# A change to a kernel

A Trainium2 kernel in Tile. Each change is traced through the code before it is run; then its result is given, and at the end why.

## The inputs

From the reference program:

~~~python
D_MODEL = 1024
BATCH = 1
SEQ = 1024
DEPTH = 2
HEAD_DIM = 64
GRID_W = 64
Q_BLOCK = 128
ROPE_THETA = 10000.0
EPS = 1e-6
FORGET_FLOOR = 1e-6
A_HEADS = 6
A_KV_HEADS = 2
B_HEADS = 6
B_QK_DIM = HEAD_DIM // 2
C_HEADS = 4
C_KEY_DIM = 64
C_VAL_DIM = 64
C_CHUNK = 64
A_WIDTH = A_HEADS * HEAD_DIM
B_WIDTH = B_HEADS * HEAD_DIM
C_WIDTH = C_HEADS * C_VAL_DIM
MIX_WIDTH = A_WIDTH + B_WIDTH + C_WIDTH
IN_SIZES = [A_HEADS * HEAD_DIM, A_KV_HEADS * HEAD_DIM, A_KV_HEADS * HEAD_DIM,
            B_HEADS * 2 * B_QK_DIM, B_HEADS * 2 * B_QK_DIM, B_HEADS * HEAD_DIM,
            C_HEADS * C_KEY_DIM, C_HEADS * C_KEY_DIM, C_HEADS * C_KEY_DIM,
            C_HEADS * C_VAL_DIM, C_HEADS * C_VAL_DIM]
IN_TOTAL = sum(IN_SIZES)
D_FF = 4 * D_MODEL
kernel_name = "hymba_style_bidir_hybrid_encoder"
_first_inputs = setup_inputs
_narrow_inputs = setup_inputs
~~~

The reference program's inputs, by name, type and shape:

~~~text
x: float32 [1, 1024, 1024]
c: float32 [1, 1024]
w_mod: float32 [2, 1024, 6144]
b_mod: float32 [2, 6144]
w_in: float32 [2, 1024, 3072]
a_qk_norm: float32 [2, 2, 64]
diff_lambda: float32 [2, 4, 32]
diff_subln: float32 [2, 64]
hgrn_lower_bounds: float32 [2, 256]
hgrn_norm: float32 [2, 64]
w_out: float32 [2, 1024, 1024]
w_ff1: float32 [2, 1024, 4096]
w_ff2: float32 [2, 4096, 1024]
final_norm: float32 [1024]
~~~

## The kernel

This version passes the check below. Parts that the changes do not touch are left out, as marked.

~~~python
import math
from contextlib import ExitStack
import numpy as np
import concourse.bass as bass
import concourse.tile as tile
from concourse import mybir
from concourse._compat import with_exitstack
F32 = mybir.dt.float32
F32R = mybir.dt.float32r
I32 = mybir.dt.int32
AF = mybir.ActivationFunctionType
ALU = mybir.AluOpType
AX = mybir.AxisListType
PSUM = bass.MemoryType.PSUM
DRAM = bass.MemoryType.DRAM
P = 128
D = 1024
S = 1024
KT = D // P
HALF = 512
NFF = 4 * D // P
DEPTH = 2
EPS = 1e-6
FORGET_FLOOR = 1e-6
TINY = 1e-37
CH = 128
NCH = S // CH
LEVELS = (128, 64, 32, 16)
MID = 8
QSCALE = 2.0 ** -24
CSEQ = "fofsffosffsf"
XAT, SAT = 4, 7
NIN = 4
MB = 9
LH = 8
OPRE = 6
DEFER = (False, False)
MODAUX = 0
MACT = ()
OPN = (((0, 3, 6), False, (1, 3, 5)), ((), False, ()))
TAILW = 256
LAG = 99
NEARLY = 2
FINPE = ()
ONPE = ()
LOPOOL = ((), ())
START1 = (True, (0, 2, 4, 6), False)
NIP = ()
ZB = 0
FORD = "xawn"
HP = {"C": 1000, "in": 1000, "post": 1000, "start": 3000, "start1": 1200}
ORDER = """b0 m lm v0 m B00 v1 bk1 m bq1 m bk2 B10 bq2 B20 ak lb m aq0 aq1
aq2 m ff m fb A00 A10 m ci A20 cq0 cg0 cq1 cg1 A21 C A01 A11 B01 B21 B11"""
RAWA = 1
BPOOL = ((1, 1, 1), (1, 1, 1))
MWB = 2
STB = 2
QSTB, KSTB, PB, PTB, T2B, WB, NB, RAWF, WFB = 4, 2, 3, 6, 6, 3, 3, 2, 4
NLEV = len(LEVELS)
SWAP16 = [(i + 16) % 32 for i in range(32)]
T_AQ, T_AK, T_BQ, T_BK, T_CQ, T_CG = 0, 3, 4, 7, 10, 12
G_V0, G_V1, G_FF, G_FB, G_CI = 0, 1, 2, 3, 4
def rope_tables():
    inv = np.float32(10000.0) ** (-np.arange(0, 32, 2, dtype=np.float32) / np.float32(32))
    t = np.arange(S)
    row = (t // 64).astype(np.float32)[:, None] * inv[None, :]
    col = (t % 64).astype(np.float32)[:, None] * inv[None, :]
    one = t.astype(np.float32)[:, None] * inv[None, :]
    out = np.zeros((4, P, S), np.float32)
    for p in range(P):
        sgn = np.float32(-1.0 if (p % 32) < 16 else 1.0)
        a = (row if (p % 64) < 32 else col)[:, p % 16]
        b = one[:, p % 16]
        out[0, p], out[1, p] = np.cos(a), sgn * np.sin(a)
        out[2, p], out[3, p] = np.cos(b), sgn * np.sin(b)
    return out
def halves(L):
    u = np.arange(CH)
    first = u % L < L // 2
    return u[first], u[~first]
def scan_tables():
    r = np.arange(CH)
    kcols, qcols = [], []
    m = np.zeros((2, CH, NLEV + 2, CH), np.float32)
    for i, L in enumerate(LEVELS):
        for u in range(CH):
            bd = (u // L) * L + L // 2
            if u >= bd:
                m[0, (r >= bd) & (r <= u), i, u] = 1
                m[1, (r >= bd) & (r < u), i, u] = 1
            else:
                m[0, (r > u) & (r < bd), i, u] = 1
                m[1, (r >= u) & (r < bd), i, u] = 1
    for u in range(CH):
        bd = (u // MID) * MID + MID // 2
        if u >= bd:
            m[0, (r >= bd) & (r <= u), NLEV, u] = 1
            m[1, (r >= bd) & (r < u), NLEV, u] = -1
        else:
            m[0, (r > u) & (r < bd), NLEV, u] = -1
            m[1, (r >= u) & (r < bd), NLEV, u] = 1
        m[0, r <= u, NLEV + 1, u] = 1
        m[1, r >= u, NLEV + 1, u] = 1
    eye = np.eye(CH, dtype=np.float32)
    scm, sck = [], []
    for d in range(2):
        hv = [halves(L) for L in LEVELS]
        kc = [m[d, :, i, hv[i][d]].T for i in range(NLEV)]
        qc = [m[d, :, i, hv[i][1 - d]].T for i in range(NLEV)]
        scm.append(np.concatenate(kc + [-m[d, :, NLEV]] + qc + [m[d, :, NLEV], m[d, :, NLEV + 1]], 1))
        sck.append(np.concatenate([eye[:, hv[i][d]] for i in range(NLEV)] + [eye], 1))
    tri = np.stack([(r[:, None] > r[None, :]), (r[:, None] < r[None, :])]).astype(np.float32)
    lev = np.zeros((CH, NLEV + 2, CH), np.int32)
    for i, L in enumerate(LEVELS):
        lev[:, i, :] = (r[:, None] // L == r[None, :] // L) & (r[:, None] // (L // 2) != r[None, :] // (L // 2))
    lev[:, NLEV, :] = (r[:, None] // MID == r[None, :] // MID) & (r[:, None] > r[None, :])
    lev[:, NLEV + 1, :] = r[:, None] == r[None, :]
    return np.stack(scm), np.stack(sck), tri, lev
def const_arrays():
    ident = np.eye(P, dtype=np.float32)
    ones = np.ones((P, P), np.float32)
    b = np.arange(P) // 64
    bones = (b[:, None] == b[None, :]).astype(np.float32)
    r = np.arange(8)[:, None, None]
    sel = (r == 4 * (np.arange(P)[None, None, :] // 64) + np.arange(4)[None, :, None]).astype(np.float32)
    m, mk, tri, lev = scan_tables()
    return {
        "cst": np.ascontiguousarray(np.stack([ident, ones, bones])),
        "sel": sel,
        "rope": rope_tables(),
        "scm": m,
        "sct": tri,
        "sck": mk,
        "scl": lev,
    }
@with_exitstack
def tile_hybrid_encoder(ctx: ExitStack, tc: tile.TileContext, I, out, depth=DEPTH, dbg=None):
    nc = tc.nc
    dma = nc.sync.dma_start
    from contextlib import nullcontext
    def hp(k):
        return tc.high_priority(offset=HP[k]) if k in HP else nullcontext()
    nc.scalar.preload_act_table_set("natural_log_exp_and_others")
    dram = ctx.enter_context(tc.tile_pool(name="dram", bufs=1, space=DRAM))
    const = ctx.enter_context(tc.tile_pool(name="const", bufs=1, side="left"))
    psmm = ctx.enter_context(tc.tile_pool(name="psmm", bufs=2, space=PSUM))
    psS = ctx.enter_context(tc.tile_pool(name="psS", bufs=2, space=PSUM))
    psx = ctx.enter_context(tc.tile_pool(name="psx", bufs=2, space=PSUM))
    def mmt():
        return psmm.tile([P, HALF], F32, name="mm", tag="mm")
    def auxt():
        return psx.tile([P, HALF], F32, name="aux", tag="aux")
    def big():
        return psS.tile([P, S], F32, name="S", tag="S")
    cst = const.tile([P, 3, P], F32, name="cst")
    ident, ones, bones = cst[:, 0, :], cst[:, 1, :], cst[:, 2, :]
    sel = const.tile([8, 4, P], F32, name="sel")
    fing = const.tile([P, KT], F32, name="fing")
    modc = [const.tile([P, 48], F32, name=f"modc{l}") for l in range(depth)]
    def load_constants():
        dma(cst, I["cst"].rearrange("i p n -> p i n"))
        dma(modc[0], I["b_mod"][0])
        dma(sel, I["sel"])
        dma(fing, I["fin"])
        for l in range(1, depth):
            dma(modc[l], I["b_mod"][l])
    def sigmoid_parts(pool, z, n, tag, bufs=None):
        a = pool.tile([P, n], F32, name="sg_a", tag=tag, bufs=bufs)
        nc.scalar.activation(a, z, AF.Abs)
        nc.scalar.activation(a, a, AF.Exp, scale=-1.0)
        nc.scalar.activation(a, a, AF.Ln, bias=1.0)
        nc.vector.scalar_tensor_tensor(a, z, 0.0, a, op0=ALU.min, op1=ALU.subtract)
        return a
    cond = const.tile([P, KT], F32, name="cond")
    cin = const.tile([P, KT], F32, name="cin")
    with hp("start"):
        dma(cin, I["cT"])
        ls = sigmoid_parts(const, cin, KT, "ls_c", None)
        nc.scalar.activation(cond, ls, AF.Exp)
        nc.vector.tensor_mul(cond, cond, cin)
    def modulation(l, pool, pieces, on_act):
        for pc_ in pieces:
            acc = pool.tile([P, HALF], F32, name="macc", tag="macc", bufs=1)
            for kt in range(KT):
                w = pool.tile([P, HALF], F32, name="mw", tag="mw", bufs=MWB)
                dma(w, I["w_mod"][l, kt * P:(kt + 1) * P, pc_ * HALF:(pc_ + 1) * HALF])
                c = cond[:, kt:kt + 1]
                if on_act:
                    if kt == 0:
                        nc.scalar.activation(acc, w, AF.Copy, scale=c)
                    else:
                        nc.scalar.activation(w, w, AF.Copy, scale=c)
                        nc.gpsimd.tensor_add(acc, acc, w)
                elif kt == 0:
                    nc.vector.tensor_scalar_mul(acc, w, c)
                else:
                    nc.vector.scalar_tensor_tensor(acc, w, c, acc, op0=ALU.mult, op1=ALU.add)
            mod_pending.append((l, pc_, acc))
            if not DEFER[l]:
                modulation_sums()
    def modulation_sums():
        while mod_pending:
            l, pc_, acc = mod_pending.pop(0)
            with hp("mod"):
                ps = (mmt, auxt)[MODAUX]()
                for j in range(4):
                    nc.tensor.matmul(ps[:, j:j + 1], acc[:, j * P:(j + 1) * P], ones[:, 0:1], start=True, stop=True)
            m = modc[l][:, pc_ * 4:pc_ * 4 + 4]
            nc.vector.tensor_add(m, m, ps[:, 0:4])
            if pc_ // 2 in (1, 4):
                nc.vector.tensor_scalar_add(m, m, 1.0)
    mod_pending = []
    def modulation_start(l, pool, hook):
        cw = pool.tile([P, KT, 15], F32, name="cw", tag="cw", bufs=1)
        nc.gpsimd.memset(cw, 0.0)
        nc.vector.tensor_copy(cw[:, :, 7:8], cond.unsqueeze(2))
        acc = pool.tile([P, D], F32, name="macc0", tag="macc0", bufs=1)
        ps = auxt()
        for kt in range(KT):
            hook(kt)
            w1, w0 = [pool.tile([P, D], F32, name="mw8", tag="mw8", bufs=MB) for _ in range(2)]
            ks = slice(kt * P, (kt + 1) * P)
            dma(w1, I["w_mod"][l, ks, D:2 * D])
            dma(w0, I["w_mod"][l, ks, 0:D])
            if kt == 0:
                nc.vector.tensor_scalar_mul(acc, w1, cond[:, 0:1])
            else:
                nc.vector.scalar_tensor_tensor(acc, w1, cond[:, kt:kt + 1], acc, op0=ALU.mult, op1=ALU.add)
            for j in range(KT):
                nc.tensor.matmul(ps[0:8, 0:P], cw[:, kt, 7 - j:15 - j], w0[:, j * P:(j + 1) * P],
                                 start=kt == 0 and j == 0, stop=kt == KT - 1 and j == KT - 1)
        hook(KT)
        rows = pool.tile([8, P], F32, name="mrow", tag="mrow", bufs=1)
        nc.scalar.copy(rows, ps[0:8, 0:P])
        pt = auxt()
        for j in range(KT):
            nc.tensor.matmul(pt[:, 8 + j:9 + j], acc[:, j * P:(j + 1) * P], ones[:, 0:1], start=True, stop=True)
        nc.tensor.transpose(pt[:, 0:8], rows, ident[0:8, 0:8])
        m = modc[l][:, 0:16]
# ... lines 240 to 242 left out
    def wunit(pool, src):
        if isinstance(pool, list):
            pool.append(pool.pop(0))
            pool = pool[-1]
        raw = pool.tile([P, D], F32, name="w_raw", tag="w_raw", bufs=raw_bufs[0])
        dma(raw, src)
        hi = pool.tile([P, D], F32R, name="w_hi", tag="w_hi")
        nc.scalar.copy(hi, raw)
        lo = pool.tile([P, D], F32R, name="w_lo", tag="w_lo")
        nc.gpsimd.tensor_sub(lo, raw, hi.bitcast(F32))
        return hi, lo
    def mm3(ps, wh, wl, ah, al, first, last):
        nc.tensor.matmul(ps, wh, ah, start=first, stop=False)
        nc.tensor.matmul(ps, wh, al, start=False, stop=False)
        nc.tensor.matmul(ps, wl, ah, start=False, stop=last)
    def split(dst_hi, dst_lo, src, eng=None):
        nc.scalar.copy(dst_hi, src)
        (eng or nc.gpsimd).tensor_sub(dst_lo, src, dst_hi.bitcast(F32))
    def rstd_tile(ps, scale, m, y, t, eng, eps=EPS):
        nc.vector.tensor_scalar(m, ps, -0.5 * scale, -0.5 * eps, op0=ALU.mult, op1=ALU.add)
        nc.scalar.activation(y, m, AF.Ln, scale=-2.0)
        nc.scalar.activation(y, y, AF.Exp, scale=-0.5)
        nc.scalar.activation(t, y, AF.Square)
        eng.tensor_mul(t, t, m)
        nc.vector.scalar_tensor_tensor(y, t, 1.5, y, op0=ALU.add, op1=ALU.mult)
        return y
    def norm_tiles(pool):
        return (pool.tile([P, HALF], F32, name="n_acc", tag="n2"), pool.tile([P, HALF], F32, name="n_y", tag="n_y", bufs=1),
                pool.tile([P, HALF], F32, name="n_t2", tag="n2"))
    def norm_stats(pool, xh, pst, sqtag="n2", on_pe=False, cs=slice(0, HALF), tiles=None, pooladd=()):
        if tiles is None:
            acc = pool.tile([P, HALF], F32, name="n_acc", tag="n2")
# ... lines 275 to 277 left out
        for j in range(KT):
            sq = acc
            if j > 0:
                sq = pool.tile([P, HALF], F32, name="n_sq", tag=sqtag, bufs=2 if sqtag == "ffr" else None)[:, cs]
# ... lines 282 to 284 left out
            elif j > 0:
                (nc.gpsimd if j in pooladd else nc.vector).tensor_add(acc, acc, sq)
        if not on_pe:
            nc.tensor.matmul(ps, ones, acc, start=True, stop=True)
        if tiles is None:
            y = pool.tile([P, HALF], F32, name="n_y", tag="n_y", bufs=1)
            t = pool.tile([P, HALF], F32, name="n_t2", tag="n2")
        return rstd_tile(ps, 1.0 / D, acc, y[:, cs], t[:, cs], nc.vector)
    def norm_out(hpool):
        return [hpool.tile([P, KT, HALF], F32R, name=n, tag="h") for n in ("h_hi", "h_lo")]
    def norm_apply(pool, hpool, xh, y, l, which, inplace, onpool=(), cs=slice(0, HALF), dst=None):
        sh, sc = modc[l][:, 24 * which:24 * which + 8], modc[l][:, 24 * which + 8:24 * which + 16]
        hi, lo = dst or norm_out(hpool)
        for j in range(KT):
            x, h, o = xh[j][:, cs], hi[:, j, cs], lo[:, j, cs]
            t = x if inplace else pool.tile([P, HALF], F32, name="n_t", tag="n2")[:, cs]
# ... lines 301 to 314 left out
    def norm_mod(pool, hpool, xh, l, which, pst, inplace, onpool=(), on_pe=False, pooladd=()):
        return norm_apply(pool, hpool, xh, norm_stats(pool, xh, pst, on_pe=on_pe, pooladd=pooladd), l, which, inplace, onpool)
    def dt_(name, shape):
        return dram.tile(shape, F32, name=name)
# ... lines 319 to 321 left out
    for l in range(depth):
        s = Scr()
        s.x = [[dt_(f"x{l}_{j}_{i}", [P, HALF]) for i in range(2)] for j in range(KT)]
        s.aq = [dt_(f"aq{l}_{j}", [2, P, S]) for j in range(3)]
        s.ak = dt_(f"ak{l}", [2, P, S])
        s.bq = [dt_(f"bq{l}_{j}", [2, P, S]) for j in range(3)]
        s.bk = [dt_(f"bk{l}_{j}", [2, P, S]) for j in range(3)]
# ... lines 329 to 335 left out
    def proj_feat(h, wts):
        ps = mmt()
        hi, lo = h
        for kt in range(KT):
            wh, wl = wts[0][:, kt * P:(kt + 1) * P], wts[1][:, kt * P:(kt + 1) * P]
            mm3(ps, wh, wl, hi[:, kt, :], lo[:, kt, :], kt == 0, kt == KT - 1)
        return ps
# ... lines 343 to 355 left out
    def rope_store(tp, z, sh, cosT, sinT, hs, dst):
        nc.vector.stream_shuffle(sh, z, SWAP16)
        nc.gpsimd.tensor_mul(sh, sh, sinT[:, hs])
        nc.gpsimd.tensor_mul(z, z, cosT[:, hs])
        nc.vector.tensor_add(z, z, sh)
        hi = tp.tile([P, HALF], F32R, name="r_hi", tag="thi", bufs=2)
        lo = tp.tile([P, HALF], F32R, name="r_lo", tag="tlo", bufs=2)
        split(hi, lo, z)
        dma(dst[0, :, hs], hi.bitcast(F32))
        dma(dst[1, :, hs], lo.bitcast(F32))
    def a_post(tp, pt, ps, gcol, cosT, sinT, half, dst):
        hs = slice(half * HALF, (half + 1) * HALF)
        z = tp.tile([P, HALF], F32, name="z", tag="t2")
        nc.scalar.copy(z, ps)
        sq = tp.tile([P, HALF], F32, name="zsq", tag="t2")
# ... lines 371 to 373 left out
        y = tp.tile([P, HALF], F32, name="zy", tag="t2")
        t = tp.tile([P, HALF], F32, name="zt", tag="t2")
# ... lines 376 to 378 left out
    def b_post(tp, zp, ps, scale, cosT, sinT, half, dst):
        hs = slice(half * HALF, (half + 1) * HALF)
        z = zp.tile([P, HALF], F32, name="z", tag="t2")
        nc.scalar.activation(z, ps, AF.Copy, scale=scale)
        t = tp.tile([P, HALF], F32, name="zt", tag="t2")
        rope_store(tp, z, t, cosT, sinT, hs, dst)
    def v_post(tp, ps, tt, heads, s):
        hd = tp.tile([P, 4, 2, 64], F32, name="v_st", tag="st", bufs=STB)
        nc.scalar.copy(hd.rearrange("p h t c -> p t h c"), ps.rearrange("p (t h c) -> p t h c", t=2, h=4))
        for k, h in enumerate(heads):
            dma(s.v[h][:, tt:tt + 2, :], hd[:, k])
    def sm_scores(qs, ks, sl):
        sp = big()
        for hh in range(2):
            for i, q in enumerate(qs):
                nc.tensor.matmul(sp[:, hh * HALF:(hh + 1) * HALF], q[:, sl], ks[:, hh * HALF:(hh + 1) * HALF],
                                 start=i == 0, stop=i == len(qs) - 1)
        return sp
    def sm_exp(ap, sp, nm, z):
        nc.vector.tensor_reduce(nm, sp, axis=AX.X, op=ALU.max, negate=True)
        p = ap["P"].tile([P, S], F32, name="pr", tag="pr")
        nc.scalar.activation(p, sp, AF.Exp, bias=nm, accum_out=z)
        return p
    def token_rows(ap, rr, func, scale, bank):
        nc.tensor.transpose(bank[0:8, 0:P], rr, ident)
        rt = ap["tp"].tile([8, P], F32, name="rt", tag="rt", bufs=1)
        nc.scalar.activation(rt, bank[0:8, 0:P], func, scale=scale)
        return rt
    def transpose_out(p, pt, qb, engines):
        for g in range(2):
            tp = auxt()
            for j in range(4):
                kt = g * 4 + j
                nc.tensor.transpose(tp[:, j * P:(j + 1) * P], p[:, kt * P:(kt + 1) * P], ident)
            engines[g](pt[g][:, :, qb * P:(qb + 1) * P], tp.rearrange("p (j q) -> p j q", j=4))
    def pv(vt, pts, o, hp):
        ps = auxt()
        for kt in range(KT):
            for c in range(2):
                nc.tensor.matmul(ps[64 * c:64 * c + 64, 0:256], vt[:, kt, :], pts[c][kt // 4][:, kt % 4, :],
                                 start=kt == 0, stop=kt == KT - 1)
        nc.scalar.copy(o[64 * hp:64 * hp + 64, 0:256], ps[0:64, 0:256])
        nc.vector.tensor_copy(o[64 * hp:64 * hp + 64, 256:512], ps[64:128, 0:256])
    def load_v(ap, s, h):
        vt = ap["V"].tile([P, KT, 64], F32, name="vt", tag="vt")
        dma(vt, s.v[h])
        return vt
    def o_store(tp, o, cs, l, row, hq):
        n = 256
        hi = tp.tile([P, n], F32R, name="o_hi", tag="ahi", bufs=1)
        lo = tp.tile([P, n], F32R, name="o_lo", tag="alo", bufs=1)
        split(hi, lo, o[:, cs])
        ds = slice(hq * HALF + cs.start, hq * HALF + cs.stop)
        dma(scr[l].o[row][0, :, ds], hi.bitcast(F32))
        dma(scr[l].o[row][1, :, ds], lo.bitcast(F32))
    def pt_tiles(ap):
        return [ap["PT"].tile([P, 4, 256], F32, name="pt", tag="pt", bufs=PTB) for _ in range(2)]
    def attention_a(ap, l, heads, hq):
        s = scr[l]
        hs = slice(hq * HALF, (hq + 1) * HALF)
        for h in heads:
            g = h // 3
            if ap.get("ag") != (g, hq):
                ap["ag"] = (g, hq)
                ks = ap["kst"].tile([P, S], F32R, name="ks", tag="kst")
                for i in range(2):
                    dma(ks.bitcast(F32)[64 * i:64 * i + 64, :], s.ak[i, g * 64:(g + 1) * 64, :])
                ap["ak"], ap["av"] = ks, load_v(ap, s, g)
            ks, vt = ap["ak"], ap["av"]
            if h % 2 == 0:
                ap["o"] = ap["O"].tile([P, HALF], F32, name="o", tag="o")
                ap["rr"] = ap["sm"].tile([P, 8], F32, name="rr", tag="rr", bufs=2)
# ... lines 451 to 453 left out
            for i in range(2):
                q = ap["qst"].tile([P, HALF], F32R, name="qs", tag="qst")
# ... lines 456 to 459 left out
            for qp in range(2):
                pts.append(pt_tiles(ap))
                for qb in range(2):
                    b = 2 * qp + qb
                    c = (h % 2) * 4 + b
                    col = ap["sm"].tile([P, 4], F32, name="col", tag="col")
# ... lines 466 to 480 left out
    def attention_b(ap, l, lamc, subg, heads, hq):
        s = scr[l]
        hs = slice(hq * HALF, (hq + 1) * HALF)
        for h in heads:
            if h % 2 == 0:
                ap["o"] = ap["O"].tile([P, HALF], F32, name="o", tag="o")
                ap["rr"] = ap["sm"].tile([P, 8], F32, name="rr", tag="rr", bufs=2)
# ... lines 488 to 490 left out
            for c in range(2):
                r0 = ((2 * h + c) % 4) * 32
                ks = ap["kst"].tile([P, S], F32R, name="ks", tag="kst")
                qs = ap["qst"].tile([P, HALF], F32R, name="qs", tag="qst")
# ... lines 495 to 501 left out
            for qp in range(2):
                pts.append(pt_tiles(ap))
                for qb in range(2):
# ... lines 505 to 507 left out
                    col = ap["sm"].tile([P, 4], F32, name="col", tag="col")
# ... lines 509 to 525 left out
            if h % 2 == 1:
                tp = ap["tp"]
                rt = token_rows(ap, rr, AF.Square, math.sqrt(64 * EPS), auxt())
                for q in range(2):
                    cs = slice(q * 256, q * 256 + 256)
                    sq, y, t = [tp.tile([P, 256], F32, name="oq", tag="at1", bufs=3) for _ in range(3)]
# ... lines 532 to 540 left out
    def silu_store(tp, ps, half, dst, scale):
        hs = slice(half * HALF, (half + 1) * HALF)
        z = tp.tile([P, HALF], F32, name="z", tag="t2")
        nc.scalar.copy(z, ps)
        a = sigmoid_parts(tp, z, HALF, "t2")
        nc.scalar.activation(a, a, AF.Exp)
        nc.vector.scalar_tensor_tensor(z, z, scale, a, op0=ALU.mult, op1=ALU.mult)
        dma(dst[:, hs], z)
    def gates_store(tp, ps, tt, d, s, lb, lolb):
        n = HALF
        z = tp.tile([P, n], F32, name="z", tag="t2")
        nc.scalar.copy(z, ps)
        a = sigmoid_parts(tp, z, n, "t2")
        def two(t):
            return t.rearrange("p (t c) -> p t c", t=2)
        def bc(t):
            return t.unsqueeze(1).to_broadcast([P, 2, 256])
        nc.vector.tensor_add(two(a), two(a), bc(lolb))
        nc.vector.tensor_sub(z, a, z)
        nc.scalar.activation(a, a, AF.Exp)
        nc.vector.tensor_add(two(a), two(a), bc(lb))
        nc.vector.tensor_scalar_max(a, a, FORGET_FLOOR)
        nc.scalar.activation(a, a, AF.Ln)
        for i, t in enumerate((a, z)):
            st = tp.tile([P, 2, 2, 2, P], F32R, name="g_st", tag="st", bufs=STB)
# ... lines 566 to 570 left out
    def scan_c(cf, cp, l, hgain, fronts_done):
        s = scr[l]
        NC = I["scm"].shape[2]
        NK = I["sck"].shape[2]
        LB = 64 * NLEV
        def rounded(name, src, n):
            t = cf.tile([P, 2, n], F32R, name=name, tag=name, bufs=1)
            for d in range(2):
                ld = cf.tile([P, n], F32, name="c_ld", tag="lf2")
                dma(ld, src[d])
                nc.vector.tensor_copy(t[:, d, :], ld)
            return t
# ... lines 583 to 586 left out
        onr = cf.tile([P, 2], F32R, name="onr", tag="onr", bufs=1)
        nc.vector.tensor_copy(onr, ones[:, 0:2])
        scl = cp.tile([P, NLEV + 2, P], I32, name="scl", tag="scl", bufs=1)
        dma(scl, I["scl"])
        st = cp.tile([P, 2, 2, NCH, P], F32, name="st", tag="st", bufs=1)
        nc.gpsimd.memset(st.rearrange("p a b c e -> p (a b c e)"), 0.0)
        dg = cp.tile([P, 2, 2, P], F32, name="dg", tag="dg", bufs=1)
        nc.gpsimd.memset(dg.rearrange("p a b t -> p (a b t)"), 0.0)
        for i in range(NCH - 1):
            ch = (i, NCH - 1 - i)
            lf = cf.tile([P, 2, 2, 4, P], F32R, name="lf1", tag="lf2")
            vv = cp.tile([P, 2, 2, P], F32, name="vv1", tag="vp2")
# ... lines 599 to 613 left out
            ex = cf.tile([P, 2, 2, P], F32, name="ex1", tag="ex1", bufs=2)
            nc.scalar.activation(ex.rearrange("p a b c -> p (a b c)"), es, AF.Exp)
            lam = cf.tile([P, 8], F32, name="lam1", tag="lam1")
# ... lines 617 to 631 left out
        NT = 2 * CH
        eng = nc.gpsimd
        def front(pr, c0, res):
            tsl = slice(c0 * CH, c0 * CH + NT)
            lf = cf.tile([P, 2, 2, 4, P], F32R, name="lf2", tag="lf2")
            dma(lf.bitcast(F32).rearrange("p c d h n -> p c (d h n)"),
                s.lf[pr][c0:c0 + 2].rearrange("c p d h n -> p c (d h n)"))
            vp = cp.tile([P, 2, 2, P], F32, name="vp2", tag="vp2")
# ... lines 640 to 644 left out
            qt = cf.tile([P, NT], F32, name="q2", tag="q2")
            dma(qt, s.cq[pr][:, tsl])
            gt = cp.tile([P, NT], F32, name="g2", tag="g2")
            dma(gt, s.cg[pr][:, tsl])
            K = cp.tile([P, NLEV, NT], F32, name="K", tag="K")
            Q = cp.tile([P, NLEV, 2, 2, 64], F32, name="Q", tag="Q")
            Km = cp.tile([P, 2, NT], F32, name="Km", tag="Km")
            Qm = cp.tile([P, 2, 2, NT], F32, name="Qm", tag="Qm")
# ... lines 653 to 680 left out
        def scores(res):
            pr, c0, tsl, vp, gt, K, Q, Km, Qm = res
            A = cp.tile([P, 2, 2, P], F32, name="A", tag="A")
            def score(pairs):
                sp = [mmt(), mmt()]
                for i, (k, q) in enumerate(pairs):
                    for c in range(2):
                        for h in range(2):
                            hs = slice(64 * h, 64 * h + 64)
                            o = (2 * i + c) * P
                            nc.tensor.matmul(sp[h][:, o:o + P], k(hs, c), q(hs, c), start=True, stop=True)
                return [t.rearrange("p (i c t) -> p i c t", i=2, c=2) for t in sp]
            def natural(t, i):
                hf = LEVELS[i] // 2
                return lambda hs, c: t[hs, i, :, c, :].rearrange("p x (b l) -> p b x l", l=hf)
            def mid(t):
                return lambda hs, c: t[hs, c * CH:(c + 1) * CH]
            def bc(i):
                return scl[:, i, :].unsqueeze(1).to_broadcast([P, 2, P])
# ... lines 700 to 715 left out
        def output(res):
# ... lines 717 to 724 left out
            o = cp.tile([P, NT], F32, name="o2", tag="o2")
            nc.scalar.activation(o, op[:, 0:NT], AF.Copy, scale=1.0 / QSCALE)
            yield
            sq = cp.tile([P, NT], F32, name="sq2", tag="t1", bufs=4)
# ... lines 729 to 731 left out
            y = cp.tile([P, NT], F32, name="y2", tag="t1", bufs=4)
            t = cp.tile([P, NT], F32, name="t2c", tag="t1", bufs=4)
# ... lines 734 to 736 left out
            hi = cp.tile([P, NT], F32R, name="o_hi", tag="ohi", bufs=1)
            lo = cp.tile([P, NT], F32R, name="o_lo", tag="olo", bufs=1)
# ... lines 739 to 746 left out
            if n < len(units):
                res[n] = []
                run["f"] = front(*units[n], res[n])
            if 0 <= n - 1 < len(units):
                run["s"] = scores(res[n - 1])
            if 0 <= n - 2 < len(units):
                run["o"] = output(res[n - 2])
            for k in CSEQ:
                if k in run:
                    next(run[k], None)
            if n == len(units) - 1:
                fronts_done()
    SIDES = ("left", "right")
    def open_pools(specs):
        c = ExitStack()
        return c, {n: c.enter_context(tc.tile_pool(name=nm, bufs=b, side=sd)) for n, nm, b, sd in specs}
    def load_x(pool, l, half, tag="x"):
        xh = []
        for j in range(KT):
            x = pool.tile([P, HALF], F32, name="x", tag=tag)
            dma(x, I["xT"][j * P:(j + 1) * P, half * HALF:(half + 1) * HALF] if l == 0 else scr[l].x[j][half])
            xh.append(x)
        return xh
    def load_x2(pool):
        xh = []
        for j in range(0, KT, 2):
            x = pool.tile([P, 2, HALF], F32, name="x2", tag="mw8", bufs=MB)
            for i in range(2):
                dma(x[:, i, :], I["xT"][(j + i) * P:(j + i + 1) * P, HALF:])
                xh.append(x[:, i, :])
        return xh
    hctx, h_ = open_pools([("h", "h0", 4, "left")])
    c0, q0 = open_pools([("x", "x_in", KT, "right"), ("n", "n_in", NIN, "right"), ("m", "m_in", 1, "right")])
    xin = []
    def hook(n):
        if n == XAT:
            xin.append(load_x(q0["x"], 0, 0))
            load_constants()
        elif n == SAT:
            y = norm_stats(q0["n"], xin[0], auxt)
            for j in range(KT):
                nc.vector.tensor_mul(xin[0][j], xin[0][j], y)
    with hp("start"):
        modulation_start(0, q0["m"], hook)
        hT = [norm_apply(q0["n"], h_["h"], xin[0], None, 0, 0, True)]
    with hp("start1"):
        xin.append(load_x2(q0["m"]))
        hT.append(norm_mod(q0["n"], h_["h"], xin[1], 0, 0, auxt, *START1))
    c0.close()
    for l in range(depth):
        s = scr[l]
        A, B = SIDES[l % 2], SIDES[1 - l % 2]
        last = l == depth - 1
        lam_init = 0.8 - 0.6 * math.exp(-0.3 * l)
        wctx, w_ = open_pools([("tp", f"t_in{l}", T2B, A), ("w", f"w_in{l}", WB, A)] +
                               ([("z", f"z_in{l}", ZB, A)] if l > 0 and ZB else []))
        actx, ap = open_pools([(n, f"at{l}_{n}", b, B) for n, b in (
            ("tp", 1), ("kst", KSTB), ("qst", QSTB), ("V", 2), ("P", PB), ("PT", 3), ("O", 2), ("sm", 4))])
        wp, tp = w_["w"], w_["tp"]
        raw_bufs[0] = RAWA
        pp = const
        pc = pp.tile([P, 4], F32, name=f"pc{l}")
        dma(pc, I["gains"][l])
        nc.vector.tensor_scalar_mul(pc[:, 0:1], pc[:, 0:1], 0.125)
        nc.vector.tensor_scalar_mul(pc[:, 2:3], pc[:, 2:3], 1.0 - lam_init)
        lam2 = pp.tile([P, 3], F32, name=f"lam2_{l}")
        lb = tp.tile([P, 256], F32, name="lb", tag="lb", bufs=1)
        lolb = tp.tile([P, 256], F32, name="lolb", tag="lolb", bufs=1)
        def lambda_column():
            lp = tp.tile([P, 4, 32], F32, name="lp", tag="t2")
            dma(lp.rearrange("p a b -> p (a b)"), I["lam"][l].partition_broadcast(P))
            pr_ = tp.tile([P, 2, 32], F32, name="pr_", tag="t2")
            for i in range(2):
                nc.vector.tensor_mul(pr_[:, i, :], lp[:, 2 * i, :], lp[:, 2 * i + 1, :])
            nc.vector.reduce_sum(lam2[:, 0:2], pr_, axis=AX.X)
            nc.scalar.activation(lam2[:, 0:2], lam2[:, 0:2], AF.Exp)
            nc.vector.tensor_sub(lam2[:, 2:3], lam2[:, 0:1], lam2[:, 1:2])
            nc.vector.tensor_scalar(lam2[:, 2:3], lam2[:, 2:3], lam_init, -1.0, op0=ALU.add, op1=ALU.mult)
        def lower_bounds():
            lbt = tp.tile([P, DEPTH, 256], F32, name="lbt", tag="t2")
            dma(lbt.rearrange("p a b -> p (a b)"), I["lbs"].partition_broadcast(P))
            nc.vector.tensor_max(lb, lbt[:, 0, :], lbt[:, 1, :])
            for i in range(DEPTH):
                nc.vector.tensor_sub(lbt[:, i, :], lbt[:, i, :], lb)
            nc.scalar.activation(lbt.rearrange("p a b -> p (a b)"), lbt.rearrange("p a b -> p (a b)"), AF.Exp)
            nc.vector.tensor_add(lb, lbt[:, 0, :], lbt[:, 1, :])
            nc.vector.reciprocal(lb, lb)
            for i in range(DEPTH):
                nc.vector.tensor_mul(lbt[:, i, :], lbt[:, i, :], lb)
            if l == 0:
                nc.vector.tensor_sub(lb, lbt[:, 0, :], lbt[:, 0, :])
            else:
                nc.vector.tensor_add(lb, lbt[:, 0, :], lbt[:, 1, :])
                nc.vector.tensor_sub(lb, lb, lbt[:, 0, :])
            nc.vector.tensor_scalar(lb, lb, 0.0, 1.0, op0=ALU.max, op1=ALU.min)
            nc.vector.tensor_scalar(lolb, lb, -1.0, 1.0, op0=ALU.mult, op1=ALU.add)
            nc.vector.tensor_scalar_max(lolb, lolb, TINY)
            nc.scalar.activation(lolb, lolb, AF.Ln)
        def feat_tiles(jobs):
            with hp('in'):
                feat_tiles_(jobs)
        def tok_group(g, post):
            with hp('in'):
                tok_group_(g, post)
        def feat_tiles_(jobs):
            ws = [wunit(wp, I["w_feat"][l, j[0]]) for j in jobs]
            for half in range(2):
                for w, j in zip(ws, jobs):
                    ps = proj_feat(hT[half], w)
                    with hp('post'):
                        j[1](ps, half)
        def tok_group_(g, post):
            units = [wunit(wp, I["w_tok"][l, g, i]) for i in range(2)]
            for tt in range(0, NCH, 2):
                ps = proj_tok(hT, units, tt)
                with hp('post'):
                    post(ps, tt)
        def tables(i):
            c = tp.tile([P, S], F32, name="cosT", tag="tab", bufs=2)
            dma(c, I["rope"][i])
            sn = tp.tile([P, S], F32, name="sinT", tag="tab", bufs=2)
            dma(sn, I["rope"][i + 1])
            return c, sn
        def ci_post(ps, tt):
            z = tp.tile([P, HALF], F32, name="z", tag="t2")
            nc.scalar.copy(z, ps)
            dma(s.cv[tt:tt + 2].rearrange("t p c -> p t c"), z.rearrange("p (t c) -> p t c", t=2))
        jc = lambda t, dst, sc: (t, lambda ps, half: silu_store(tp, ps, half, dst, sc))
        lamc, subg = lam2[:, 2:3], pc[:, 2:3]
        qsc = 32.0 ** -0.5
        mp = [range(4, 12)] if l == 0 else [[]]
        def mod_some(n):
            modulation_sums()
            modulation(0, tp, mp[0][:n], bool(mp[0]) and mp[0][0] in MACT)
            mp[0] = mp[0][n:]
        tab = {}
        def table(i):
            if i not in tab:
                tab[i] = tables(i)
            return tab[i]
        def rope_b(k, dst, sc):
            t = table(2)
            return (k, lambda ps, half: b_post(tp, w_.get("z", tp), ps, sc, t[0], t[1], half, dst))
        def rope_a(k, dst, g):
            t = table(0)
            return (k, lambda ps, half: a_post(tp, ap["PT"], ps, pc[:, g:g + 1], t[0], t[1], half, dst))
        jobs = {
            "v0": lambda: tok_group(G_V0, lambda ps, tt: v_post(tp, ps, tt, (0, 1, 2, 3), s)),
            "v1": lambda: tok_group(G_V1, lambda ps, tt: v_post(tp, ps, tt, (4, 5, 6, 7), s)),
            "ff": lambda: tok_group(G_FF, lambda ps, tt: gates_store(tp, ps, tt, 0, s, lb, lolb)),
            "fb": lambda: tok_group(G_FB, lambda ps, tt: gates_store(tp, ps, tt, 1, s, lb, lolb)),
            "ci": lambda: tok_group(G_CI, ci_post),
            "m": lambda: mod_some(1),
            "lm": lambda_column,
            "lb": lower_bounds,
            "ak": lambda: feat_tiles([rope_a(T_AK, s.ak, 1)]),
            "b0": lambda: feat_tiles([rope_b(T_BK, s.bk[0], 1.0), rope_b(T_BQ, s.bq[0], qsc)]),
            "cq0": lambda: feat_tiles([jc(T_CQ, s.cq[0], 0.125 * QSCALE)]),
            "cq1": lambda: feat_tiles([jc(T_CQ + 1, s.cq[1], 0.125 * QSCALE)]),
            "cg0": lambda: feat_tiles([jc(T_CG, s.cg[0], 1.0)]),
            "cg1": lambda: feat_tiles([jc(T_CG + 1, s.cg[1], 1.0)]),
        }
        for j in range(3):
            jobs[f"bk{j}"] = lambda j=j: feat_tiles([rope_b(T_BK + j, s.bk[j], 1.0)])
            jobs[f"bq{j}"] = lambda j=j: feat_tiles([rope_b(T_BQ + j, s.bq[j], qsc)])
            jobs[f"aq{j}"] = lambda j=j: feat_tiles([rope_a(T_AQ + j, s.aq[j], 0)])
        def attend(tok):
            k, pr, hq = tok[0], int(tok[1]), int(tok[2])
            with hp("att"):
                if k == "A":
                    attention_a(ap, l, (2 * pr, 2 * pr + 1), hq)
                else:
                    ap["ag"] = None
                    attention_b(ap, l, lamc, subg, (2 * pr, 2 * pr + 1), hq)
        def load_o(half, pool, rows, oT=None):
            if oT is None:
                oT = [pool.tile([P, KT, HALF], F32R, name="oT", tag="h") for _ in range(2)]
            for j in rows:
                for i in range(2):
                    dma(oT[i].bitcast(F32)[:, j, :], s.o[j][i, :, half * HALF:(half + 1) * HALF])
            return oT
        for tok in ORDER.split():
            if tok == "C":
                wctx.close()
                hctx.close()
                octx, o_ = open_pools([("h", f"o{l}", 2, A)])
                heads0 = load_o(0, o_["h"], range(OPRE))
                bctx, b_ = open_pools([("c", f"cb{l}", 2, B)])
                cctx, c_ = open_pools([("c", f"ca{l}", 2, A)])
                def early_weights():
                    cctx.close()
                    raw_bufs[0] = 1
                    wctx, w_ = open_pools([("w", f"w0_{l}", WFB // 2, A)])
                    return wctx, w_["w"], [wunit(w_["w"], I["w_out"][l, j]) for j in range(NEARLY)]
                early = []
                with hp("C"):
                    scan_c(c_["c"], b_["c"], l, pc[:, 3:4], lambda: early.append(early_weights()))
                bctx.close()
            elif tok[0] in "AB":
                attend(tok)
            else:
                jobs[tok]()
        fbufs = {"x": KT, "n": NB, "a": 4, "w": WFB // 2}
        wctx, w_first, units0 = early[0]
        fctx, f_ = open_pools([(n, f"ff{l}_{n}", fbufs[n], A) for n in FORD])
        npool, act = f_["n"], f_["a"]
        wp = [f_["w"], w_first]
        g1, g2 = modc[l][:, 16:24], modc[l][:, 40:48]
        G = 2
        NG = NFF // G
        def out_proj(half, xpool, hpool, oT, rows):
            hs = slice(half * HALF, (half + 1) * HALF)
            first = units0 if half == 0 else [wunit(wp, I["w_out"][l, 0])]
            oT = load_o(half, hpool, rows, oT)
            xh = load_x(xpool, l, half)
            for j in range(KT):
                ps = proj_feat(oT, first[j] if j < len(first) else wunit(wp, I["w_out"][l, j]))
                nc.vector.scalar_tensor_tensor(xh[j], ps, g1[:, j:j + 1], xh[j], op0=ALU.mult, op1=ALU.add)
            if dbg is not None and l == 0:
                for j in range(KT):
                    dma(dbg["x1"][j * P:(j + 1) * P, hs], xh[j])
            return xh, norm_mod(npool, hpool, xh, l, 1, (mmt, auxt)[half], False, *OPN[half])
        def w1_units(g):
            return [wunit(wp, I["w_ff1"][l, g * G + i]) for i in range(G)]
        def w2_units(g):
            return [wunit(wp, I["w_ff2"][l, (g * G + i) * P:(g * G + i + 1) * P, :]) for i in range(G)]
        def ff1(h, w1):
            outs = []
            for i in range(G):
                ps = proj_feat(h, w1[i])
                a = act.tile([P, 2, HALF], F32R, name="act", tag="act")
                r = npool.tile([P, HALF], F32, name="ff_r", tag="ffr", bufs=2)
                nc.scalar.activation(r, ps, AF.Relu)
                nc.scalar.activation(a[:, 0, :], r, AF.Square)
                nc.vector.tensor_mul(r, r, r)
                nc.gpsimd.tensor_sub(a[:, 1, :], r, a[:, 0, :].bitcast(F32))
                outs.append(a)
            return outs
        def ff2(xh, w2, acts, wide, c0=0, n=HALF):
            cs = slice(c0, c0 + n)
            for j in range(KT):
                if not wide:
                    ps = mmt()
                elif j % 2 == 0:
                    sp = big()
                    ps = sp[:, 0:n]
                else:
                    ps = sp[:, HALF:HALF + n]
                ws = slice(j * P, (j + 1) * P)
                for i in range(G):
                    mm3(ps, w2[i][0][:, ws], w2[i][1][:, ws], acts[i][:, 0, cs], acts[i][:, 1, cs], i == 0, i == G - 1)
                if not wide:
                    nc.vector.scalar_tensor_tensor(xh[j], ps, g2[:, j:j + 1], xh[j], op0=ALU.mult, op1=ALU.add)
                elif j % 2 == 1:
                    for k in range(2):
                        x = xh[j - 1 + k][:, cs]
                        nc.vector.scalar_tensor_tensor(x, sp[:, k * HALF:k * HALF + n], g2[:, j - 1 + k:j + k], x,
                                                       op0=ALU.mult, op1=ALU.add)
        def ffn_half(xh, h, groups, wide, finish=None):
            groups = list(groups)
            if not groups:
                return
            prev = ff1(h, w1_units(groups[0]))
            for k, g in enumerate(groups):
                nxt = ff1(h, w1_units(groups[k + 1])) if k + 1 < len(groups) else None
                w2 = w2_units(g)
                if finish is None or nxt is not None:
                    ff2(xh, w2, prev, wide)
                else:
                    for c0 in range(0, HALF, TAILW):
                        ff2(xh, w2, prev, wide, c0, TAILW)
                        finish(slice(c0, c0 + TAILW))
                prev = nxt
        def ffn_both(xa, ha, xb, hb, groups, hook):
            prev = None
            end = groups[-1]
            for g in groups:
                w1 = w1_units(g)
                a0 = ff1(ha, w1)
                if prev is not None:
                    ff2(xb, *prev, True)
                w2 = w2_units(g)
                if g == end:
                    ff2(xa, w2, a0, True)
                a1 = ff1(hb, w1)
                if g < end:
                    ff2(xa, w2, a0, True)
                else:
                    tail(0, xa)
                prev = (w2, a1)
                hook(g)
            ff2(xb, *prev, True)
            tiles = norm_tiles(npool)
            if not last:
                nxt.append(norm_out(h_["h"]))
            ffn_half(xb, hb, range(LH), True, lambda cs: tail(1, xb, cs, tiles))
        nxt = []
        def tail(half, xh, cs=slice(0, HALF), tiles=None):
            ts = slice(half * HALF + cs.start, half * HALF + cs.stop)
            if dbg is not None and l == 0:
                for j in range(KT):
                    dma(dbg["x2"][j * P:(j + 1) * P, ts], xh[j][:, cs])
            if not last:
                for j in range(KT):
                    dma(scr[l + 1].x[j][half][:, cs], xh[j][:, cs])
            y = norm_stats(npool, xh, auxt, "ffr", half in (FINPE if last else ONPE), cs, tiles)
            if not last:
                dst = nxt[half] if half < len(nxt) else None
                r = norm_apply(npool, h_["h"], xh, y, l + 1, 0, half not in NIP, LOPOOL[half], cs, dst)
                if dst is None:
                    nxt.append(r)
                return
            for j in range(KT):
                x = xh[j][:, cs]
                if j % 3 == 2:
                    nc.scalar.activation(x, x, AF.Copy, scale=fing[:, j:j + 1])
                    nc.gpsimd.tensor_mul(x, x, y)
                else:
                    nc.vector.scalar_tensor_tensor(x, x, fing[:, j:j + 1], y, op0=ALU.mult, op1=ALU.mult)
                dma(out[j * P:(j + 1) * P, ts], x)
        def hook(g):
            modulation_sums()
            if l + 1 < depth and 0 <= g - LH < 6:
                modulation(l + 1, mpool, (2 * (g - LH), 2 * (g - LH) + 1), False)
        x0, h0 = out_proj(0, f_["x"], o_["h"], heads0, range(OPRE, KT))
        ffn_half(x0, h0, range(LH - 1), False)
        actx.close()
        hctx, h_ = open_pools([("h", f"h{l + 1}", 2 if last else 4, B)])
        xctx, x_ = open_pools([("x", f"xb{l}", KT, B)] + ([] if last else [("m", f"m{l}", 1, B)]))
        mpool = x_.get("m")
        x1, h1 = out_proj(1, x_["x"], h_["h"], None, range(KT))
        ffn_half(x0, h0, range(LH - 1, LH), True)
        ffn_both(x0, h0, x1, h1, range(LH, NG), hook)
        hT = nxt
        xctx.close()
        fctx.close()
        wctx.close()
        octx.close()
    hctx.close()
def lay_out(inputs):
    a = {k: np.asarray(v) for k, v in inputs.items()}
    def feat(w):
        k, n = w.shape
        return w.reshape(k // P, P, n // P, P).transpose(2, 1, 0, 3).reshape(n // P, P, k)
    def tok(w):
        return w.reshape(2, 4, P, 256).transpose(0, 2, 1, 3).reshape(2, P, 1024)
    o = {}
    o["xT"] = a["x"][0].T
    o["cT"] = a["c"].reshape(KT, P).T
    o["w_mod"] = a["w_mod"]
    o["b_mod"] = a["b_mod"].reshape(DEPTH, 48, P).transpose(0, 2, 1)
    wf, wt = [], []
    for l in range(DEPTH):
        w = a["w_in"][l]
        fc = [w[:, 0:512], w[:, 640:1408], w[:, 1792:2048], w[:, 2816:3072]]
        wf.append(feat(np.concatenate(fc, 1)))
        v = np.concatenate([w[:, 512:640], w[:, 1408:1792]], 1)
        wt.append(np.stack([tok(v[:, 0:256]), tok(v[:, 256:512]), tok(w[:, 2048:2304]), tok(w[:, 2304:2560]),
                            tok(w[:, 2560:2816])]))
    o["w_feat"], o["w_tok"] = np.stack(wf), np.stack(wt)
    o["w_out"] = np.stack([feat(a["w_out"][l]) for l in range(DEPTH)])
    o["w_ff1"] = np.stack([feat(a["w_ff1"][l]) for l in range(DEPTH)])
    o["w_ff2"] = a["w_ff2"]
    qk = a["a_qk_norm"]
    o["gains"] = np.stack([np.stack([np.tile(qk[l, 0], 2), np.tile(qk[l, 1], 2), np.tile(a["diff_subln"][l], 2),
                                     np.tile(a["hgrn_norm"][l], 2)], 1) for l in range(DEPTH)])
    o["lam"] = a["diff_lambda"].reshape(DEPTH, 128)
    o["lbs"] = a["hgrn_lower_bounds"].reshape(DEPTH * 256)
    o["fin"] = a["final_norm"].reshape(KT, P).T
    o.update(const_arrays())
    return {k: np.ascontiguousarray(v) for k, v in o.items()}
def kernel(**inputs):
    import concourse.bacc as bacc
    from concourse.bass_utils import run_bass_kernel_spmd
    nc = bacc.Bacc("TRN2", target_bir_lowering=False, num_devices=1)
    data = lay_out(inputs)
    aps = {}
    for name, arr in data.items():
        aps[name] = nc.dram_tensor(f"in_{name}", arr.shape, mybir.dt.from_np(arr.dtype), kind="ExternalInput").ap()
    out = nc.dram_tensor("out_0_dram", (D, S), F32, kind="ExternalOutput").ap()
    with tile.TileContext(nc, schedule_with_timeline_sim=True) as tc:
        tile_hybrid_encoder(tc, aps, out)
    r = run_bass_kernel_spmd(nc, [{f"in_{k}": v for k, v in data.items()}], core_ids=[0])
    got = r.results[0]["out_0_dram"]
    return np.ascontiguousarray(np.asarray(got).T)[None]
~~~

## The check

Each version is built for the chip and then run in the instruction-level simulator with its race detector on. The run must end, and the outputs must be finite and agree with the reference within bounds. A version can fail by a data race, a semaphore race, a deadlock, NaN or inf, wrong values, a read of memory that it has not written, or a refusal by the build. The simulator fills memory that was never written with NaN and refuses most reads of bytes that still belong to an earlier tile. Tile gives a tile its slot at its first write; tiles of one tag take their slots in the order in which the code first writes them, while other ready work may be reordered; a deadlock over slots is found when the kernel is built.

## Change 1, to the kernel above

~~~diff
--- before.py
+++ after.py
@@ -33,7 +33,7 @@
 NIN = 4
 MB = 9
 LH = 8
-OPRE = 6
+OPRE = (3, 4, 5)
 DEFER = (False, False)
 MODAUX = 0
 MACT = ()
@@ -49,8 +49,8 @@
 ZB = 0
 FORD = "xawn"
 HP = {"C": 1000, "in": 1000, "post": 1000, "start": 3000, "start1": 1200}
-ORDER = """b0 m lm v0 m B00 v1 bk1 m bq1 m bk2 B10 bq2 B20 ak lb m aq0 aq1
-aq2 m ff m fb A00 A10 m ci A20 cq0 cg0 cq1 cg1 A21 C A01 A11 B01 B21 B11"""
+ORDER = """b0 m lm v0 m B00 v1 bk1 m bq1 m bk2 B10 bq2 B20 lb m ff m fb m ci ak aq0 aq1
+aq2 m cq0 cg0 cq1 cg1 C A00 A10 A20 A01 A11 A21 B01 B21 B11"""
 RAWA = 1
 BPOOL = ((1, 1, 1), (1, 1, 1))
 MWB = 2
@@ -930,7 +930,7 @@
                 wctx.close()
                 hctx.close()
                 octx, o_ = open_pools([("h", f"o{l}", 2, A)])
-                heads0 = load_o(0, o_["h"], range(OPRE))
+                heads0 = load_o(0, o_["h"], OPRE)
                 bctx, b_ = open_pools([("c", f"cb{l}", 2, B)])
                 cctx, c_ = open_pools([("c", f"ca{l}", 2, A)])
                 def early_weights():
@@ -1068,7 +1068,7 @@
             modulation_sums()
             if l + 1 < depth and 0 <= g - LH < 6:
                 modulation(l + 1, mpool, (2 * (g - LH), 2 * (g - LH) + 1), False)
-        x0, h0 = out_proj(0, f_["x"], o_["h"], heads0, range(OPRE, KT))
+        x0, h0 = out_proj(0, f_["x"], o_["h"], heads0, [j for j in range(KT) if j not in OPRE])
         ffn_half(x0, h0, range(LH - 1), False)
         actx.close()
         hctx, h_ = open_pools([("h", f"h{l + 1}", 2 if last else 4, B)])
~~~

### Trace

1. Hunks in order.
 - `OPRE = (3, 4, 5)`: an integer becomes a tuple of rows of the mixed output.
 - `ORDER`: all A attention moves after `C`; `lb`, `ff`, `fb`, `ci` move ahead of `ak`. Touches pools `tp`, `w`, the attention pools `ap`, and the DRAM tiles `s.*`.
 - `load_o(0, o_["h"], OPRE)`: the prefetch covers rows 3, 4, 5 into the two `oT` tiles, tag `h`, 2 slots.
 - `out_proj(0, ...)` receives `[j for j in range(KT) if j not in OPRE]`.

2. Does any printed use still treat `OPRE` as a number? The two uses were `range(OPRE)` and `range(OPRE, KT)`, and both are changed. The list is [0, 1, 2, 6, 7]; with (3, 4, 5) that is eight rows, each once. `load_o` only runs `for j in rows`, so a tuple and a list both work.

3. Are rows 3 to 5 of half 0 written before the prefetch? The mix widths are A 384, B 384, C 256, so 128-wide rows are A 0-2, B 3-5, C 6-7. The exact row argument at the `o_store` calls is left out; the old `range(6)` before `C` agrees with this layout. B00, B10 and B20 all stand before `C` in the new text, and `dma(scr[l].o[row][0, :, ds], ...)` with hq=0 fills columns 0 to 511. The prefetch reads `half * HALF` with half 0, the same columns. The read therefore follows its writer, and the dependency through the DRAM tile is tracked.

4. Rows 0-2 for half 0 come from A00, A10, A20, now after `C`. Their loads are inside `out_proj`, at `oT = load_o(half, hpool, rows, oT)`, after the whole `ORDER` loop. Rows 6, 7 come from the scan, also earlier. `proj_feat` then reads kt 0 to 7, all written. For half 1, `range(KT)` loads after A01, A11, A21, B01, B21, B11: all six tokens are present.

5. Do the producers still precede their readers?
 - `lb` precedes `ff` and `fb`, which read `lb` and `lolb`.
 - `ff`, `fb`, `ci`, `cq0`, `cg0`, `cq1`, `cg1` all precede `C`, so `s.lf`, `s.cq`, `s.cg` and `s.cv` have writers.
 - `ak` and `aq0..2` precede A00.
 - `v0` gives v heads 0 to 3, covering both A groups and B00; `v1` precedes B10.
 Every read has an earlier writer.

6. Modulation pieces: `mp` holds `range(4, 12)`, eight pieces, one per `m`. New text: after b0, v0, bk1, bq1, lb, ff, fb, aq2. That is eight, all before `wctx.close()`, and `DEFER` False closes each sum at once. `g1` and `g2`, columns 16-23 and 40-47, are complete before `out_proj`.

7. Rope tables: tag `tab` has 2 slots. `table(2)` takes both at `b0`; `table(0)` takes both at `ak`. Is a B rope used after `ak`? The last is `bq2`, before `lb`. The old pair can be released, so no slot cycle forms.

8. Does anything in A attention use a pool closed at `C`? It uses `ap` keys `kst`, `V`, `O`, `sm`, `qst`, `PT`, `tp`, `P`. These belong to `actx`, closed only after the first `ffn_half`. `a_post`, which uses the `w` context's `tp`, runs before `C`. The middle of `attention_a` is left out; A01 and A11 already ran after `C` in the passing order, and the pool arguments are shown.

9. The cached `ks` and `vt` are keyed by `ap["ag"]`. A00: h=0 loads (0,0), h=1 keeps it. A10: h=2 keeps it, h=3 loads (1,0). A20 keeps it. A01 loads (0,1), A11 h=3 loads (1,1), A21 keeps it. B20 set None before A00, so no stale key survives, and B01 clears it again. One `kst` tile and one `V` tile are held while the next is loaded into the second slot: 2 slots suffice.

10. Does the early weight load wait on A? `early_weights` makes two units in slots of its own pool, raw with one slot: the second raw load waits for the first unit's copy and subtraction. Neither waits on attention. The units are read in `out_proj`. No cycle appears, and pool sizes, sides and closing order are unaltered.

11. Forecast: no fault found. The riskiest new access is the delayed load of rows 0-2 into `oT` beside rows 3-5 prefetched earlier; `oT = load_o(half, hpool, rows, oT)` after all A tokens closes it. A pass is expected.

Verdict before the run: it passes the check (chance of passing: 94 in 100).

### Result

The version passed the check. It also gave the right result on a Trainium2 chip.

## Why change 1 passed

A near version produced NaN or inf:

~~~text
NonfiniteError: o0_0_126 has 65536 nan elements, 100%
~~~

From that version to this one:

~~~diff
--- before.py
+++ after.py
@@ -34,5 +34,5 @@
 MB = 9
 LH = 8
-OPRE = 6
+OPRE = (3, 4, 5)
 DEFER = (False, False)
 MODAUX = 0
@@ -931,5 +931,5 @@
                 hctx.close()
                 octx, o_ = open_pools([("h", f"o{l}", 2, A)])
-                heads0 = load_o(0, o_["h"], range(OPRE))
+                heads0 = load_o(0, o_["h"], OPRE)
                 bctx, b_ = open_pools([("c", f"cb{l}", 2, B)])
                 cctx, c_ = open_pools([("c", f"ca{l}", 2, A)])
@@ -1069,5 +1069,5 @@
             if l + 1 < depth and 0 <= g - LH < 6:
                 modulation(l + 1, mpool, (2 * (g - LH), 2 * (g - LH) + 1), False)
-        x0, h0 = out_proj(0, f_["x"], o_["h"], heads0, range(OPRE, KT))
+        x0, h0 = out_proj(0, f_["x"], o_["h"], heads0, [j for j in range(KT) if j not in OPRE])
         ffn_half(x0, h0, range(LH - 1), False)
         actx.close()
~~~

The new `ORDER` puts `A00 A10 A20` after `C`, while `heads0 = load_o(0, o_["h"], OPRE)` is traced at `C`. Rows 0 to 2 of half 0 then have no writer yet, so prefetching them reads a DRAM tile before its bytes exist. Tile takes dependencies from the order in which the code traces accesses, so a later `o_store` cannot make an earlier load wait.

`OPRE = (3, 4, 5)` keeps it right: it prefetches only the B rows, whose half-0 columns `B00`, `B10` and `B20` store before `C`. The list `[j for j in range(KT) if j not in OPRE]` is [0, 1, 2, 6, 7], loaded in `out_proj` after the whole `ORDER` loop.

The near version, with `OPRE = 6`, loads `range(6)` at `C`, rows 0 to 2 among them. Its run says `o0_0_126 has 65536 nan elements, 100%`. 65536 is 128 × 512, likely the half-0 columns of a layer-0 row read while still the simulator's NaN fill; the name's exact meaning is not printed. The old order, with A00, A10 and A20 before `C`, protected `range(6)` in the kernel above. The deciding rule comes from the code's trace order and the stated NaN fill.

The trace in hindsight. Steps 3 and 4 decided it: rows 3 to 5 have their writers before `C`, rows 0 to 2 are loaded only in `out_proj`. The recounts hold: five rows left plus three prefetched make eight, and eight `m` tokens match `range(4, 12)`. The row numbers passed to `o_store` stand in left-out lines; step 3 inferred them from the widths and said so. Step 8 also leaned on left-out lines of `attention_a`. The pass settles both doubts for this order, and the chip run gave the right result as well.

To carry over. When producers are moved past a prefetch in a Tile kernel, list the rows the prefetch reads and find each row's store earlier in trace order; a later store cannot feed it.
